# A change to a kernel

A Trainium2 kernel in raw Bass. Each change is traced through the code before it is run; then its result is given, and at the end why.

## The inputs

From the reference program:

~~~python
D_MODEL = 1024
BATCH = 1
SEQ = 1024
DEPTH = 2
N_EVEN = (DEPTH + 1) // 2
N_ODD = DEPTH // 2
MLA_HEADS = 8
MLA_NOPE = 64
MLA_ROPE = 32
MLA_V = 64
MLA_Q_RANK = 256
MLA_KV_RANK = 128
MLA_COLS = MLA_Q_RANK + MLA_KV_RANK + MLA_ROPE
MLA_SCALE = (MLA_NOPE + MLA_ROPE) ** -0.5
Q_BLOCK = 128
GDN_HEADS = 8
GDN_DK = 64
GDN_DV = 64
GDN_CONV = 4
GDN_CHUNK = 64
GDN_QKV = GDN_HEADS * (2 * GDN_DK + GDN_DV)
GDN_COLS = GDN_QKV + 2 * GDN_HEADS + GDN_HEADS * GDN_DV
HY_IN = MLA_COLS + GDN_COLS
HY_MIX = MLA_HEADS * MLA_V + GDN_HEADS * GDN_DV
RET_HEADS = 8
RET_DK = D_MODEL // RET_HEADS
RET_DV = 2 * D_MODEL // RET_HEADS
RET_CHUNK = 128
RET_IN = RET_HEADS * (2 * RET_DK + 2 * RET_DV)
RET_MIX = RET_HEADS * RET_DV
N_GROUPS = 4
EXPERTS_PER_GROUP = 8
N_EXPERTS = N_GROUPS * EXPERTS_PER_GROUP
TOP_K_IN_GROUP = 2
EXPERT_FF = 512
MOE_BLOCK = 128
ROPE_BASE = 10000.0
LN_EPS = 1e-5
RMS_EPS = 1e-6
DEEPNORM_ALPHA = (2.0 * DEPTH) ** 0.25
N_MOD = 6
~~~

The reference program's inputs, by name, type and shape:

~~~text
x: float32 [1, 1024, 1024]
c: float32 [1, 1024]
positions: int32 [1, 1024]
ada_w: float32 [2, 1024, 6144]
ada_b: float32 [2, 6144]
ln_mix_g: float32 [2, 1024]
ln_mix_b: float32 [2, 1024]
ln_ffn_g: float32 [2, 1024]
ln_ffn_b: float32 [2, 1024]
hy_w_in: float32 [1, 1024, 2480]
mla_q_norm: float32 [1, 256]
mla_w_uq: float32 [1, 256, 768]
mla_kv_norm: float32 [1, 128]
mla_w_ukv: float32 [1, 128, 1024]
gdn_conv_w: float32 [1, 4, 1536]
gdn_a_log: float32 [1, 8]
gdn_dt_bias: float32 [1, 8]
gdn_norm: float32 [1, 64]
hy_w_out: float32 [1, 1024, 1024]
ret_w_in: float32 [1, 1024, 6144]
ret_gn_g: float32 [1, 2048]
ret_gn_b: float32 [1, 2048]
ret_w_out: float32 [1, 2048, 1024]
moe_w_group: float32 [2, 1024, 4]
moe_b_group: float32 [2, 4]
moe_w_expert: float32 [2, 1024, 32]
moe_b_expert: float32 [2, 32]
moe_w_gate: float32 [2, 32, 1024, 512]
moe_w_up: float32 [2, 32, 1024, 512]
moe_w_down: float32 [2, 32, 512, 1024]
~~~

## The kernel

This version passes the check below. Parts that the changes do not touch are left out, as marked.

~~~python
import math
from contextlib import ExitStack
import numpy as np
import concourse.bass as bass
from concourse import mybir
from concourse.alu_op_type import AluOpType as ALU
P = 128
D = 1024
T = 1024
NT = T // P
KD = D // P
DEPTH = 2
NMOD = 6
# ... lines 14 to 17 left out
HEADS = 8
# ... lines 19 to 23 left out
CONV = 4
QKV = HEADS * 3 * GD
CT = QKV // P
HY_IN = MLA_COLS + QKV + 2 * HEADS + HEADS * GD
RDK, RDV = 128, 256
# ... lines 29 to 49 left out
class Chain:
    def __init__(self, eng, sem, base=0):
        self.eng, self.sem, self.base, self.n = eng, sem, base, 0
    def mark(self, ins):
        ins.then_inc(self.sem, 1)
        self.n += 1
    def do(self, ins):
        self.mark(ins)
        self.eng.wait_ge(self.sem, self.base + self.n)
class Program:
    def __init__(self, nc, io):
        self.nc, self.io = nc, io
        self.keep = ExitStack()
        self.stages, self.left, self.cleared = 0, [], []
    def sb(self, ctx, name, shape, dt=F32):
        return ctx.enter_context(self.nc.sbuf_tensor(name, shape, dt))
    def ps(self, ctx, name, shape, dt=F32):
        return ctx.enter_context(self.nc.psum_tensor(name, shape, dt))
    def sems(self, ctx, tag, *names):
        while self.cleared and self.cleared[0][0] < self.stages:
            for h in self.cleared.pop(0)[1]:
                self.nc.release_semaphore(h)
        got = [self.nc.alloc_semaphore(f"{tag}_{n}") for n in names]
        ctx.callback(self.left.extend, got)
        return got
    def columns(self, t):
        return self.hT[:, :, t * P:(t + 1) * P]
    def keep_warm(self, pe, bank, n):
        for _ in range(n):
            pe.matmul(bank, self.ident[:, :], self.cos[:, :, :].rearrange("p t f -> p (t f)"), start=True, stop=True,
                      skip_group_check=True)
# ... lines 81 to 91 left out
        return ctx.enter_context(self.nc.Block(no_gpsimd_drain=True))
def ada_panel(io, v, kk):
    layer, m = v // NMOD, v % NMOD
    return io["ada_w"][layer, kk * P:(kk + 1) * P, m * D:(m + 1) * D]
def constants(g, x, hw):
    nc, io = g.nc, g.io
    k = g.keep
    g.ident = g.sb(k, "ident", [P, P])
    g.ones = g.sb(k, "ones", [P, P])
    g.upto = g.sb(k, "upto", [P, P])
    g.before = g.sb(k, "before", [P, P])
    g.future = g.sb(k, "future", [P, P])
    g.futureT = g.sb(k, "futureT", [P, P])
    g.cos = g.sb(k, "cos", [P, NT, NFREQ])
# ... lines 106 to 111 stand in the diff
    g.iota = g.sb(k, "iota", [P, P])
    g.tok = g.sb(k, "tok", [P, 2, NT])
    g.low_half = g.sb(k, "low_half", [P, 1])
    g.quarter = g.sb(k, "quarter", [P, 1])
    NV = DEPTH * NMOD * KD
    with ExitStack() as ctx:
        iota_i = g.sb(ctx, "iota_i", [P, P], I32)
        tok_i = g.sb(ctx, "tok_i", [P, NT], I32)
# ... lines 120 to 126 stand in the diff
        ang = g.sb(ctx, "ang", [P, NT, NFREQ])
        turn = g.sb(ctx, "turn", [P, NT, NFREQ])
        turn_i = g.sb(ctx, "turn_i", [P, NT, NFREQ], I32)
        wada = g.sb(ctx, "wada", [P, FIRST, KD, D])
        part = g.sb(ctx, "part", [P, D])
        pv = g.ps(ctx, "pv", [P, 512])
        pm = g.ps(ctx, "pm", [P, 512])
        (vec_in, pos_in, consts, posf, angs, rope_arg, ropes, turned, colsok, cactok, added, freqs, parts,
         weighed) = g.sems(
            ctx, "c", "vec_in", "pos_in", "consts", "posf", "angs", "rope_arg", "ropes", "turned", "colsok", "cactok",
            "added", "freqs", "parts", "weighed")
        w_in = g.sems(ctx, "c", *[f"w_in{i}" for i in range(FIRST * KD)])
        block = g.stage(ctx)
        @block.sync
        def _(sp):
            sp.dma_start(rows[NV:NV + KD, :], io["c"].rearrange("b (k p) -> (b k) p", p=P)).then_inc(vec_in, 16)
            sp.dma_start(rows[0:NV, :], io["ada_b"].rearrange("l (n p) -> (l n) p", p=P)).then_inc(vec_in, 16)
# ... lines 144 to 150 stand in the diff
            for t in range(NT):
                sp.dma_start(g.xin[:, t, :], x[t * P:(t + 1) * P, :]).then_inc(g.x_in, 16)
            hw.loads(sp, io)
        @block.gpsimd
        def _(pool):
            with nc.allow_non_contiguous_dma(reason="1024 positions, once"):
                pool.dma_start(pos_i[:, :], io["positions"].rearrange("b (t p) -> p (b t)", p=P)).then_inc(pos_in, 16)
            ch = Chain(pool, consts)
# ... lines 159 to 180 left out
            ch.mark(pool.tensor_scalar(g.tok[:, 1, :], g.tok[:, 0, :], float(T), None, ALU.add))
            ch.do(pool.tensor_scalar(g.low_half[:, :], g.tok[:, 0, 0:1], P // 2 + 0.5, None, ALU.is_gt))
            ch.mark(pool.tensor_scalar(g.quarter[:, :], g.tok[:, 0, 0:1], REST + 0.5, None, ALU.is_gt))
            ch.do(pool.tensor_scalar(last[:, :], g.tok[:, 0, 0:1], CAP + 0.5, None, ALU.is_gt))
            ch.do(pool.tensor_tensor(g.quarter[:, :], g.quarter[:, :], g.low_half[:, :], ALU.add))
            ch.do(pool.tensor_tensor(g.quarter[:, :], g.quarter[:, :], last[:, :], ALU.add))
# ... lines 187 to 196 stand in the diff
                for n in range(KD):
                    mm = pe.matmul(pm[:, n:n + 1], wada[:, 0, kk, n * P:(n + 1) * P], g.cact[:, kk:kk + 1],
                                   start=(kk == 0 and n == 0), stop=(kk == KD - 1), skip_group_check=True)
            mm.then_inc(weighed, 1)
            pe.wait_ge(parts, KD)
            for n in range(KD):
                mm = pe.matmul(pm[:, KD + n:KD + n + 1], part[:, n * P:(n + 1) * P], g.ones[:, 0:1],
                               start=True, stop=True, skip_group_check=True)
# ... lines 205 to 207 left out
        C2 = float(np.float32(TWO_PI - C1))
        C3 = float(TWO_PI - C1 - C2)
        @block.vector
# ... lines 211 to 217 stand in the diff
            dve.wait_ge(freqs, NFREQ)
            for t in range(NT):
                ch.mark(dve.tensor_scalar(ang[:, t, :], freq[:, :], pos[:, t:t + 1], None, ALU.mult))
# ... lines 221 to 233 left out
            ch = Chain(dve, parts)
            for kk in range(KD):
                dve.wait_ge(w_in[KD + kk], 16)
                if kk == 0:
                    ch.do(dve.tensor_scalar(part[:, :], wada[:, 1, kk, :], g.cact[:, kk:kk + 1], None, ALU.mult))
                else:
                    ch.do(dve.scalar_tensor_tensor(out=part[:, :], in0=wada[:, 1, kk, :],
# ... lines 241 to 247 stand in the diff
            dve.wait_ge(added, 1)
            dve.tensor_scalar(g.mod[:, 0, 1, :], g.mod[:, 0, 1, :], 1.0, None, ALU.add).then_inc(added, 1)
        @block.scalar
        def _(act):
            act.wait_ge(colsok, 1)
            act.activation(g.cact[:, :], g.cols[:, NV:NV + KD], ACT.Silu).then_inc(cactok, 1)
            for n, table in enumerate((g.sin, g.cos)):
                act.wait_ge(rope_arg, n + 1)
                act.activation(table[:, :, :], table[:, :, :], ACT.Sin).then_inc(ropes, 1)
# ... lines 257 to 267 stand in the diff
                pe.wait_ge(out, t)
            for j in range(4):
                kk = 4 * half + j
                mm = pe.transpose(self.pt[half][:, j * P:(j + 1) * P], z[:, kk * P:(kk + 1) * P], self.g.ident[:, :])
# ... lines 272 to 277 stand in the diff
        ins.then_inc(self.act_out, 1)
    def vector(self, dve, t, out):
        dve.wait_ge(self.turned, 2 * t + 2)
        for kk in range(4, 8):
            ins = dve.tensor_scalar(out[:, kk, :], self.pt[1][:, (kk - 4) * P:(kk - 3) * P],
                                    self.scale[:, kk:kk + 1], self.shift[:, kk:kk + 1], ALU.mult, ALU.add)
        ins.then_inc(self.dve_out, 1)
# ... lines 285 to 287 left out
        tiles = [Turn(g, ctx, f"{tag}{i}", layer, which) for i in range(2)]
# ... lines 289 to 302 left out
def bc(ap, shape):
    return ap.to_broadcast(list(shape))
class GatedDelta:
    def __init__(self, g, ctx):
        sb = lambda name, shape: g.sb(ctx, "gd_" + name, shape)
        self.qkvT = sb("qkvT", [P, CT, T])
        self.beta = sb("beta", [P, NT, HEADS])
        self.gcol = sb("gcol", [P, NT, HEADS])
        self.ek = sb("ek", [P, NT, HEADS])
        self.egs = sb("egs", [P, NT, HEADS // 2])
        self.rows_dram = g.nc.dram_tensor("gd_rows", [NT * HEADS, P], F32).ap()
        self.inv_dram = [[g.nc.dram_tensor(f"gd_inv{k}{u}", [P, HEADS * 64], F32).ap() for u in range(2)] for k in range(2)]
        self.low_dram = [g.nc.dram_tensor(f"gd_low{u}", [64, 256], F32).ap() for u in range(2)]
class ConvolveWeights:
    def __init__(self, g, ctx):
        self.w = [ctx.enter_context(g.nc.sbuf_tensor(f"gc_w{u}", [P, KD, P], F32, side="right")) for u in range(2)]
        self.w_in = g.sems(ctx, "gc", "w_in0", "w_in1")
        self.cols = g.io["hy_w_in"][0].rearrange("(k p) n -> p k n", p=P)[:, :, MLA_COLS:MLA_COLS + QKV]
    def load(self, sp, m):
        sp.dma_start(self.w[m % 2][:, :, :], self.cols[:, :, m * P:(m + 1) * P]).then_inc(self.w_in[m % 2], 16)
def gdn_convolve(g, o, d, cw):
    nc, io = g.nc, g.io
    H = HEADS
    NQK = 2 * H * GD // P
    with ExitStack() as ctx:
# ... lines 328 to 330 left out
        rn = [g.sb(ctx, f"gc_rn{u}", [P, T]) for u in range(2)]
# ... lines 332 to 338 left out
        rows = g.sb(ctx, "gc_rows", [NT * H, P])
# ... lines 340 to 346 left out
        added, weighed, modded, modone, ffn_turned, ffn_kept = g.sems(
            ctx, "gc", "added", "weighed", "modded", "modone", "ffn_turned", "ffn_kept")
        land_in = g.sems(ctx, "gc", *[f"land_in{i}" for i in range(LAND)])
# ... lines 350 to 352 left out
        (proj, taps, made, squared, ssd, lnd, rnd, normed, vec_in, pre_a, pre_b, pre_c, lad, cums, colsd, lastd, ekd, egd,
         turned, rowsd, rows_out, gained, blanked, cleared) = g.sems(
            ctx, "gc", *"proj taps made squared ssd lnd rnd normed vec_in pre_a pre_b pre_c lad cums colsd lastd ekd egd "
            "turned rowsd rows_out gained blanked cleared".split())
        convd = g.sems(ctx, "gc", "convd0", "convd1")
        silud = g.sems(ctx, "gc", "silud0", "silud1")
# ... lines 359 to 361 left out
        def _(sp):
            sp.dma_start(dtb[:, :], io["gdn_dt_bias"].partition_broadcast(P)).then_inc(vec_in, 16)
            sp.dma_start(alog[:, :], io["gdn_a_log"].partition_broadcast(P)).then_inc(vec_in, 16)
# ... lines 365 to 401 left out
        def _(pe):
            def sums(m):
# ... lines 404 to 442 left out
        def _(dve):
# ... lines 444 to 463 left out
            def conv(m):
# ... lines 465 to 471 left out
                for back in range(1, CONV):
                    ins = dve.scalar_tensor_tensor(out=a[:, back:], in0=x[:, 0:T - back],
# ... lines 474 to 556 left out
class HybridWeights:
    def __init__(self, g, ctx):
        self.NA = MLA_COLS + 2 * HEADS
        right = lambda name, n: ctx.enter_context(g.nc.sbuf_tensor("hi_" + name, [P, KD, n], F32, side="right"))
        self.wa, self.wg = right("wa", self.NA), right("wg", HEADS * GD)
        self.w_in, self.gate_w_in = g.sems(ctx, "hi", "w_in", "gate_w_in")
# ... lines 563 to 569 left out
def hybrid_inputs(g, o, hw):
    nc, io = g.nc, g.io
# ... lines 572 to 574 left out
    with ExitStack() as ctx:
# ... lines 576 to 580 left out
        sums = [latT[:, i, :] for i in range(2)]
# ... lines 582 to 688 left out
        def _(act):
# ... lines 690 to 702 left out
            for n, (part, half) in enumerate(GROUPS):
                act.wait_ge(latTd, n + 1)
                gain = g.qnorm[:, part:part + 1] if part < 2 else g.kvnorm
                act.activation(latT[:, part, half * 512:(half + 1) * 512], pa[n % 2][:, :], ACT.Copy,
                               scale=gain).then_inc(latTok, 1)
# ... lines 708 to 714 left out
        def _(dve):
# ... lines 716 to 761 left out
            for t in range(NT):
                dve.wait_ge(qd, t + 1)
                for c0, heads in ((0, range(0, 5)), (512, range(5, 8))):
# ... lines 765 to 769 left out
                    last = Chain(dve, qrope, ch.n)
# ... lines 771 to 774 left out
def attention(g, o, cw):
    nc, io = g.nc, g.io
# ... lines 777 to 783 left out
    halves = [ITEMS[n][1] // 4 + 1 for n in range(NI)]
    halves_before = [sum(halves[:n]) for n in range(NI + 1)]
    with ExitStack() as ctx:
# ... lines 787 to 800 left out
        (krok, prepd, kept, qfirst, scored, maxed, probs, turned, pTok, pv, invd, normed, mixd) = g.sems(
            ctx, "at", "krok", "prepd", "kept", "qfirst", "scored", "maxed", "probs", "turned", "pTok",
            "pv", "invd", "normed", "mixd")
# ... lines 804 to 881 left out
        def _(act):
            def keep(m, j):
                bank = piece_bank(m, j)
                act.wait_ge(prepd, m * PIECES + j + 1)
                if j < 2:
                    cols = slice(j * 512, (j + 1) * 512)
# ... lines 888 to 893 left out
            def exps(n):
# ... lines 895 to 898 left out
                act.activation(p[n % 2][:, 0:(i + 1) * P], sc[n % 2][:, 0:(i + 1) * P], ACT.Exp,
                               bias=nmax[:, n:n + 1], scale=1.0, accum_out=tot[:, n:n + 1]).then_inc(probs, 1)
# ... lines 901 to 962 left out
def delta_rule(g, o, d):
# ... lines 964 to 966 left out
    with ExitStack() as ctx:
        sb = lambda name, shape, dt=F32: g.sb(ctx, "dr_" + name, shape, dt)
# ... lines 969 to 985 left out
        bank = [g.ps(ctx, f"dr_b{i}", [P, 512]) for i in range(8)]
# ... lines 987 to 989 left out
        S = dict(zip(names, g.sems(ctx, "dr", *names)))
# ... lines 991 to 995 left out
        col = lambda ap, n: bc(ap.unsqueeze(2), [n, H, 64])
# ... lines 997 to 999 left out
        def part(h):
# ... lines 1001 to 1129 left out
        def _(pe):
# ... lines 1131 to 1178 left out
            def tokens(b):
# ... lines 1180 to 1191 left out
            def solved_values(r):
                wait("xd", 2 * r + 2)
                wait("s12d", r + 1)
                for h in range(H):
                    for i in range(2):
                        q = slice(64 * i, 64 * i + 64)
                        mm = pe.matmul(bank[7][q, h * GD:(h + 1) * GD], SF[r % 2][:, h, q], x[:, h, :], start=True, stop=True,
                                       skip_group_check=True)
# ... lines 1200 to 1336 left out
        def _(dve):
# ... lines 1338 to 1368 left out
            def key_products(b):
# ... lines 1370 to 1375 left out
                for i in range(2):
                    for m in range(H // 2):
                        h = 2 * m + i
                        ins = dve.scalar_tensor_tensor(out=LT[b % 3][:, h, :], in0=bank[4 + i][:, m * C:(m + 1) * C],
# ... lines 1380 to 1382 left out
            def carried(r):
                wait("kvm", r + 1)
                for m in range(H // 2):
                    ins = dve.scalar_tensor_tensor(out=state[:, m, :], in0=state[:, m, :], scalar=d.egs[:, r, m:m + 1],
# ... lines 1387 to 1401 left out
            def output_norm(r):
# ... lines 1403 to 1406 left out
                for i in range(2):
                    for m in range(H // 2):
                        h = 2 * m + i
                        ins = dve.scalar_tensor_tensor(out=y[r % 2][:, h, :], in0=bank[1 + 2 * i][:, m * GD:(m + 1) * GD],
                                                       scalar=ors[:, h:h + 1], in1=gate[:, h, :], op0=ALU.mult, op1=ALU.mult)
                    ins.then_inc(S["yd"], 1)
            def differences(c):
                dve.wait_ge(grow_in[c % 2], 16 * (c // 2 + 1))
                for h in range(H):
                    ins = dve.scalar_tensor_tensor(out=dec[c % 2][:, h, :], in0=dec[c % 2][:, h, :],
# ... lines 1417 to 1446 left out
class Hybrid:
    def __init__(self, g, ctx):
        self.mixT = g.sb(ctx, "mixT0", [P, KD, T])
        self.ab = g.sb(ctx, "gdn_ab", [P, NT, 2 * HEADS])
        self.gate = g.sb(ctx, "gdn_gate", [P, NT, HEADS * GD])
        self.ffn_rows = g.sb(ctx, "ffn1_rows", [2 * KD, P])
        self.ffn_dram = g.nc.dram_tensor("ffn1_rows_dram", [2, D], F32).ap()
        self.ffn_out, self.ffn_in = g.sems(ctx, "ffn1", "out", "in")
# ... lines 1455 to 1457 left out
    def attention_inputs(self, g, ctx):
        self.latT = g.sb(ctx, "latT", [P, 3, T])
        self.wk = g.sb(ctx, "at_wk", [P, HEADS, NOPE])
        self.wk_in, = g.sems(ctx, "at", "wk_in")
# ... lines 1462 to 1464 left out
class ResidualNorm:
    def __init__(self, g, ctx, tag, x_dram, out_dram, layer, gate, gain, bias, NX, NZ, turn):
        self.NX, self.NZ, self.turn = NX, NZ, turn
        self.g, self.x_dram, self.out_dram = g, x_dram, out_dram
        self.gain_row, self.bias_row = gain, bias
        self.gate = g.mod[:, layer, gate, :]
        sb = lambda name, shape: g.sb(ctx, f"{tag}_{name}", shape)
        self.gate_b = sb("gate_b", [P, D])
        self.gain_b = sb("gain_b", [P, D])
        self.bias_b = sb("bias_b", [P, D])
# ... lines 1475 to 1485 stand in the diff
    def load_rows(self, sp):
        sp.dma_start(self.gain_b[:, :], self.gain_row.partition_broadcast(P)).then_inc(self.S["rows"], 16)
        sp.dma_start(self.bias_b[:, :], self.bias_row.partition_broadcast(P)).then_inc(self.S["rows"], 16)
    def load_x(self, sp, t):
        if t >= self.NX:
            sp.wait_ge(self.S["zsum"], t - self.NX + 1)
# ... lines 1492 to 1498 stand in the diff
        for t in range(NT + 3):
            if t < NT:
                self.load_x(sp, t)
# ... lines 1502 to 1505 left out
        for i in range(self.NZ):
            sp.wait_ge(self.stored[i], 16 * len(range(i, NT, self.NZ)))
    def gate_diag(self, dve):
        for kk in range(KD):
            dve.tensor_scalar(self.diag[:, kk, :], self.g.ident[:, :], self.gate[:, kk:kk + 1], None, ALU.mult)\
                .then_inc(self.S["diagd"], 1)
    def gate_rows(self, pe, banks):
        pe.wait_ge(self.S["diagd"], KD)
        for half in range(2):
            mm = pe.matmul(banks[:, half * 512:(half + 1) * 512], self.g.ones[:, :],
                           self.diag[:, 4 * half:4 * half + 4, :], start=True, stop=True)
        mm.then_inc(self.S["gated"], 1)
    def gate_copy(self, act, banks):
# ... lines 1519 to 1532 stand in the diff
            dve.wait_ge(S["gatec"], 1)
        if t >= self.NZ:
            dve.wait_ge(self.stored[t % self.NZ], 16 * (t // self.NZ))
            dve.wait_ge(self.turn.turned, 2 * (t - self.NZ + 1))
        dve.tensor_tensor(z[:, :], y, self.gate_b[:, :], ALU.mult).then_inc(S["zmul"], 1)
        dve.wait_ge(S["zmul"], t + 1)
        dve.wait_ge(self.x_in[t % self.NX], 16 * (t // self.NX + 1))
        dve.scalar_tensor_tensor(out=z[:, :], in0=self.x[t % self.NX][:, :], scalar=ALPHA, in1=z[:, :], op0=ALU.mult,
# ... lines 1541 to 1549 stand in the diff
        S, r = self.S, self.rstd[:, t:t + 1]
        dve.wait_ge(S["rooted"], t + 1)
        dve.reciprocal(r, r).then_inc(S["rstdd"], 1)
# ... lines 1553 to 1584 stand in the diff
        self.g, self.io, self.layer = g, g.io, layer
        right = lambda name, shape: ctx.enter_context(g.nc.sbuf_tensor(f"{tag}_{name}", shape, F32, side="right"))
        self.w, self.bias = right("w", [P, KD, self.N]), right("bias", [P, self.N])
        self.L = right("L", [P, NT, self.N])
        self.w_in, self.b_in, self.sums, self.copied, self.back, self.done = g.sems(
            ctx, tag, "w_in", "b_in", "sums", "copied", "back", "done")
    def loads(self, sp):
        io, layer = self.io, self.layer
        sp.dma_start(self.bias[:, 0:NG], io["moe_b_group"][layer].partition_broadcast(P)).then_inc(self.b_in, 16)
        sp.dma_start(self.bias[:, NG:self.N], io["moe_b_expert"][layer].partition_broadcast(P)).then_inc(self.b_in, 16)
        with self.g.nc.allow_non_contiguous_dma(reason="the group logits' weights, 16 bytes a row"):
            sp.dma_start(self.w[:, :, 0:NG], io["moe_w_group"][layer].rearrange("(k p) n -> p k n", p=P))\
# ... lines 1597 to 1643 stand in the diff
            return mixT[:, kk, t * P:(t + 1) * P] if mix_dram is None else tiles[:, t, kk, :]
        @block.sync
        def _(sp):
# ... lines 1647 to 1655 left out
        def _(pe):
# ... lines 1657 to 1659 left out
            for t in range(NT):
                if t == 2:
                    pe.wait_ge(rn.S["gatec"], 1)
                if t >= 3:
                    pe.wait_ge(rn.S["zmul"], t - 2)
                if mix_dram is not None:
                    pe.wait_ge(tile_in[t], 16)
                for kk in range(nk):
                    for half in range(2):
                        if t == 0 and half == 0 and kk % 4 == 0:
                            pe.wait_ge(w_in[kk // 4], 16)
                        mm = pe.matmul(py[t % 3][:, half * 512:(half + 1) * 512], rows_of(kk, t),
                                       ws[:, kk, half * 512:(half + 1) * 512], start=(kk == 0), stop=(kk == nk - 1))
                mm.then_inc(proj, 1)
# ... lines 1674 to 1693 stand in the diff
            if mix_dram is not None:
                act.wait_ge(w_in[nk // 4 - 1], 16)
# ... lines 1696 to 1705 stand in the diff
                rn.pool(pool, t)
class RetentionWeights:
    def __init__(self, g, ctx):
        self.w = [ctx.enter_context(g.nc.sbuf_tensor(f"ret_w{u}", [P, KD, 2 * RDK + 2 * RDV], F32, side="right"))
                  for u in range(2)]
        self.w_in = g.sems(ctx, "ret", "w_in0", "w_in1")
        w_dram = g.io["ret_w_in"][0].rearrange("(k p) n -> p k n", p=P)
        self.parts = []
        at = off = 0
        for width in (RDK, RDK, RDV, RDV):
            cols = w_dram[:, :, at:at + HEADS * width].rearrange("p k (h n) -> p k h n", n=width)
            self.parts.append((off, width, cols))
            at += HEADS * width
            off += width
    def load(self, sp, h):
        for off, width, cols in self.parts:
            sp.dma_start(self.w[h % 2][:, :, off:off + width], cols[:, :, h, :]).then_inc(self.w_in[h % 2], 16)
# ... lines 1723 to 1725 left out
def retention(g, mix_dram, rw):
    nc, io = g.nc, g.io
# ... lines 1728 to 1736 left out
    with ExitStack() as ctx:
        sb = lambda name, shape, dt=F32: g.sb(ctx, f"ret_{name}", shape, dt)
# ... lines 1739 to 1741 left out
        gain = sb("gain", [P, HEADS, RDV])
        bias = sb("bias", [P, HEADS, RDV])
        place_i = sb("place_i", [P, 1], I32)
        place = sb("place", [P, 1])
# ... lines 1746 to 1748 left out
        two = sb("two", [P, HW])
# ... lines 1750 to 1759 left out
        stats = [sb(f"stats{i}", [P, 6]) for i in range(2)]
        mv = [sb(f"mv{i}", [P, 2]) for i in range(2)]
# ... lines 1762 to 1769 left out
        S = dict(zip(names, g.sems(ctx, "ret", *names)))
        stored = g.sems(ctx, "ret", *[f"stored{i}" for i in range(4)])
        block = g.stage(ctx)
        before = lambda s: max(s, 0)
        after = lambda s: s + 1
        def left(p, upper):
            return g.hT[:, KH:KD, (2 * p + upper) * P:(2 * p + upper + 1) * P]
        def first(p, upper):
# ... lines 1778 to 1830 left out
                pool.tensor_tensor(zb, zb, gain[:, h, :], ALU.mult).then_inc(S["gained"], 1)
                pool.wait_ge(S["gained"], 3 * s + 1)
                pool.tensor_tensor(zb, zb, bias[:, h, :], ALU.add).then_inc(S["gained"], 1)
                pool.wait_ge(S["gained"], 3 * s + 2)
                pool.wait_ge(S["gated"], after(s))
                pool.tensor_tensor(zb, zb, proj[s % 4][:, G0:W], ALU.mult).then_inc(S["gained"], 1)
# ... lines 1837 to 1956 left out
        def _(act):
# ... lines 1958 to 1964 left out
            def take(s):
# ... lines 1966 to 1975 left out
                for i in range(2):
                    ins = act.activation(qk[s % 2][:, i, :], src[:, i * RDK:(i + 1) * RDK], ACT.Copy,
                                         scale=decay[:, i, h:h + 1])
# ... lines 1979 to 2123 left out
class Routing:
    def __init__(self, g, ctx, tag):
        self.weight = g.sb(ctx, f"{tag}_weight", [P, NT, 2])
        self.gate = g.sb(ctx, f"{tag}_gate", [P, D // 2])
        self.gate4 = g.sb(ctx, f"{tag}_gate4", [P, D // 4])
        self.xg = [g.sb(ctx, f"{tag}_xg{u}", [P, D]) for u in range(UNIT)]
        self.x_in = g.sems(ctx, tag, *[f"x_in{u}" for u in range(UNIT)])
        self.dest = g.sb(ctx, f"{tag}_dest", [P, 2, NBLK], I32)
        self.token = g.sb(ctx, f"{tag}_token", [P, NBLK + UNIT], I32)
        self.full = g.sb(ctx, f"{tag}_full", [1, NBLK], I32)
        self.expert = g.sb(ctx, f"{tag}_expert", [1, NBLK], I32)
        self.used = g.sb(ctx, f"{tag}_used", [1, 2], I32)
def route(g, tag, r, layer, ew, L, x_dram):
    nc, io = g.nc, g.io
    BIG = 99.0
    NH = 4
    with ExitStack() as ctx:
        sb = lambda name, shape, dt=F32: g.sb(ctx, f"{tag}_{name}", shape, dt)
# ... lines 2142 to 2144 left out
        diag = sb("diag", [P, KD, P])
        gm, gs, gi, m1, m2, ex, tw = (sb(n, [P, NT]) for n in "gm gs gi m1 m2 ex tw".split())
        first = sb("first", [P, 2, NT])
# ... lines 2148 to 2156 left out
        nb, cum, zero, more = (sb(n, [P, NE]) for n in "nb cum zero more".split())
# ... lines 2158 to 2177 left out
        S = dict(zip(names, g.sems(ctx, tag, *names)))
# ... lines 2179 to 2200 left out
        def _(pe):
# ... lines 2202 to 2223 left out
            for c in range(2):
                pe.matmul(pl[c * LOW:(c + 1) * LOW, 0:NBLK], g.ident[:, 0:LOW], pairf[:, :], start=True, stop=True,
                          skip_group_check=True)
# ... lines 2227 to 2317 left out
            dve.tensor_copy(pairT[:, :], pkT[:, :]).then_inc(S["copied"], 1)
# ... lines 2319 to 2326 left out
            dve.tensor_copy(r.token[:, :], tokf[:, :]).then_inc(S["tokens"], 1)
# ... lines 2328 to 2337 left out
class ExpertWeights:
    def __init__(self, g, ctx, tag, layer):
        io = g.io
        self.gu = [g.sb(ctx, f"{tag}_gu{u}", [P, 2, KD, FF]) for u in range(UNIT)]
        self.d = [g.sb(ctx, f"{tag}_d{u}", [P, FF // P, D]) for u in range(UNIT)]
        self.gu_in = g.sems(ctx, tag, *[f"gu_in{u}" for u in range(UNIT)])
        self.d_in = g.sems(ctx, tag, *[f"d_in{u}" for u in range(UNIT)])
        self.gate_w = io["moe_w_gate"][layer].rearrange("e (p k) f -> e p k f", p=P)
        self.up_w = io["moe_w_up"][layer].rearrange("e (p k) f -> e p k f", p=P)
        self.down_w = io["moe_w_down"][layer].rearrange("e (h p j) n -> e h p j n", p=P, j=2)
    def load_gu(self, sp, u, e):
        one = lambda ap: ap.rearrange("a p k n -> (a p) k n")
# ... lines 2350 to 2365 left out
def experts(g, tag, r, ew, x_dram, y_dram, layer):
    nc, io = g.nc, g.io
# ... lines 2368 to 2370 left out
    shift, scale = g.ffn_mod[:, layer, 0, :], g.ffn_mod[:, layer, 1, :]
    with ExitStack() as ctx:
        sb = lambda name, shape, dt=F32: g.sb(ctx, f"{tag}_{name}", shape, dt)
# ... lines 2374 to 2388 left out
        S = dict(zip(names, g.sems(ctx, tag, *names)))
# ... lines 2390 to 2447 left out
        def _(pool):
# ... lines 2449 to 2467 left out
            halves = y_dram.rearrange("r (c n) -> (r c) n", c=2)
# ... lines 2469 to 2506 left out
        def _(pe):
# ... lines 2508 to 2534 left out
            def hid_turn(n):
# ... lines 2536 to 2540 left out
                for j in range(2):
                    for c in range(2):
                        part = slice(c * 64, (c + 1) * 64)
                        mm = pe.matmul(ph[part, 4 * LOW + j * 2 * REST:4 * LOW + (j + 1) * 2 * REST],
                                       hid[1][part, j:FQ:2], g.ident[part, part], start=True, stop=True,
                                       skip_group_check=True)
                mm.then_inc(S["ht"], 1)
            def down_low(u):
                for k in range(KF):
                    for h in range(2):
                        mm = pe.matmul(pd[0][h * LOW:(h + 1) * LOW, :], hidT_low[:, k % 2, k // 2, :],
                                       ew.d[u][:, k, h * DH:(h + 1) * DH], start=(k == 0), stop=(k == KF - 1),
                                       skip_group_check=True)
# ... lines 2554 to 2705 left out
def combine(g, tag, r, y_dram, x_dram, out_dram, layer, ahead=None):
    nc, io = g.nc, g.io
    NR, NB = 4, 3
    with ExitStack() as ctx:
        sb = lambda name, shape: g.sb(ctx, f"{tag}_{name}", shape)
        gain_b, bias_b = sb("gain_b", [P, D]), sb("bias_b", [P, D])
        x = [sb(f"x{b}", [P, D]) for b in range(NR)]
        rows = [[sb(f"r{k}_{b}", [P, D]) for b in range(NR)] for k in range(2)]
# ... lines 2714 to 2716 left out
        stats = sb("stats", [P, NT, 2, 6])
        mv, rstd, nmr = sb("mv", [P, NT, 2]), sb("rstd", [P, NT]), sb("nmr", [P, NT])
        py = [g.ps(ctx, f"{tag}_py{i}", [P, D]) for i in range(NB)]
        turn = Turn(g, ctx, f"{tag}t", layer + 1, 0) if ahead else None
        names = "vec_in weighed summed stat moments rooted rstdd nmrd normed gained done".split()
        S = dict(zip(names, g.sems(ctx, tag, *names)))
# ... lines 2723 to 2778 left out
                    dve.tensor_scalar(rstd[:, t:t + 1], mv[:, t, 1:2], LN_EPS, None, ALU.add).then_inc(S["moments"], 1)
# ... lines 2780 to 2792 left out
                    dve.tensor_tensor(z[t % NR][:, :], z[t % NR][:, :], gain_b[:, :], ALU.mult).then_inc(S["gained"], 1)
# ... lines 2794 to 2817 left out
                pool.tensor_tensor(z[t % NR][:, :], z[t % NR][:, :], bias_b[:, :], ALU.add).then_inc(S["done"], 1)
# ... lines 2819 to 2822 left out
def moe(g, tag, x_dram, out_dram, layer, logits, router, following=None):
# ... lines 2824 to 2834 left out
    g.hT = ctx.enter_context(g.nc.sbuf_tensor(f"hT_{tag}", [P, KD, T], F32, side="right"))
# ... lines 2836 to 2895 left out
    arrays, io = {}, {}
# ... lines 2897 to 2899 left out
        io[name] = nc.dram_tensor(f"in_{name}_dram", a.shape, _mybir.dt.from_np(a.dtype), kind="ExternalInput").ap()
# ... lines 2901 to 2904 left out
~~~

## The check

Each version is built for the chip and then run in the instruction-level simulator with its race detector on. The run must end, and the outputs must be finite and agree with the reference within bounds. A version can fail by a data race, a semaphore race, a deadlock, NaN or inf, wrong values, a read of memory that it has not written, or a refusal by the build. The simulator fills memory that was never written with NaN and refuses most reads of bytes that still belong to an earlier tile.

## Change 1, to the kernel above

~~~diff
--- before.py
+++ after.py
@@ -106,6 +106,7 @@
     g.sin = g.sb(k, "sin", [P, NT, NFREQ])
     g.cols = g.sb(k, "cols", [P, P])
     g.convw = g.sb(k, "convw", [P, CONV, CT])
+    g.ln = g.sb(k, "ln", [P, 6, KD])
     g.mod = g.sb(k, "mod", [P, DEPTH, NMOD, KD])
     g.ffn_mod = g.sb(k, "ffn_mod", [P, DEPTH, 2, KD])
     g.cact = g.sb(k, "cact", [P, KD])
@@ -120,7 +121,8 @@
         last = g.sb(ctx, "last_quarter", [P, 1])
         counted, = g.sems(ctx, "c", "counted")
         rows = g.sb(ctx, "rows", [P, P])
-        crow = g.sb(ctx, "crow", [CONV * CT, P])
+        NC = CONV * CT
+        crow = g.sb(ctx, "crow", [NC + 6 * KD, P])
         pos_i = g.sb(ctx, "pos_i", [P, NT], I32)
         pos = g.sb(ctx, "pos", [P, NT])
         freq = g.sb(ctx, "freq", [P, NFREQ])
@@ -144,7 +146,13 @@
             sp.dma_start(rows[NV + KD:NV + KD + 2, :],
                          io["mla_q_norm"].rearrange("a (k p) -> (a k) p", p=P)).then_inc(vec_in, 16)
             sp.dma_start(rows[NV + KD + 2:NV + KD + 3, :], io["mla_kv_norm"]).then_inc(vec_in, 16)
-            sp.dma_start(crow[:, :], io["gdn_conv_w"].rearrange("a j (m p) -> (a j m) p", p=P)).then_inc(vec_in, 16)
+            sp.dma_start(crow[0:NC, :], io["gdn_conv_w"].rearrange("a j (m p) -> (a j m) p", p=P)).then_inc(vec_in, 16)
+            for n, name in enumerate(("ln_mix_g", "ln_mix_b")):
+                sp.dma_start(crow[NC + 2 * n * KD:NC + (2 * n + 2) * KD, :],
+                             io[name].rearrange("l (k p) -> (l k) p", p=P)).then_inc(vec_in, 16)
+            for n, name in enumerate(("ln_ffn_g", "ln_ffn_b")):
+                sp.dma_start(crow[NC + (4 + n) * KD:NC + (5 + n) * KD, :],
+                             io[name][0:1].rearrange("l (k p) -> (l k) p", p=P)).then_inc(vec_in, 16)
             for kk in range(KD):
                 for v in range(FIRST):
                     sp.dma_start(wada[:, v, kk, :], ada_panel(io, v, kk)).then_inc(w_in[v * KD + kk], 16)
@@ -187,10 +195,10 @@
         @block.tensor
         def _(pe):
             pe.wait_ge(consts, 9)
-            pe.wait_ge(vec_in, 5 * 16)
+            pe.wait_ge(vec_in, 9 * 16)
             pe.transpose(pv[:, 0:NV + KD + 3], rows[0:NV + KD + 3, :], g.ident[0:NV + KD + 3, 0:NV + KD + 3])\
                 .then_inc(turned, 1)
-            pe.transpose(pv[:, P:P + CONV * CT], crow[:, :], g.ident[0:CONV * CT, 0:CONV * CT]).then_inc(turned, 1)
+            pe.transpose(pv[:, P:P + NC + 6 * KD], crow[:, :], g.ident[0:NC + 6 * KD, 0:NC + 6 * KD]).then_inc(turned, 1)
             pe.wait_ge(cactok, 1)
             for kk in range(KD):
                 pe.wait_ge(w_in[kk], 16)
@@ -211,7 +219,8 @@
         def _(dve):
             dve.wait_ge(turned, 2)
             dve.tensor_copy(g.cols[:, 0:NV + KD + 3], pv[:, 0:NV + KD + 3]).then_inc(colsok, 1)
-            dve.tensor_copy(g.convw[:, :, :], pv[:, P:P + CONV * CT]).then_inc(colsok, 1)
+            dve.tensor_copy(g.convw[:, :, :], pv[:, P:P + NC]).then_inc(colsok, 1)
+            dve.tensor_copy(g.ln[:, :, :], pv[:, P + NC:P + NC + 6 * KD]).then_inc(colsok, 1)
             dve.wait_ge(pos_in, 16)
             ch = Chain(dve, angs)
             ch.do(dve.tensor_copy(pos[:, :], pos_i[:, :]))
@@ -241,7 +250,7 @@
                                                    scalar=g.cact[:, kk:kk + 1], in1=part[:, :],
                                                    op0=ALU.mult, op1=ALU.add))
             dve.wait_ge(weighed, FIRST)
-            dve.wait_ge(colsok, 2)
+            dve.wait_ge(colsok, 3)
             mod_flat = g.mod[:, :, :, :].rearrange("p l m k -> p (l m k)")
             dve.tensor_tensor(mod_flat[:, 0:FIRST * KD], pm[:, 0:FIRST * KD], g.cols[:, 0:FIRST * KD], ALU.add)\
                 .then_inc(added, 1)
@@ -257,11 +266,23 @@
     g.qnorm = g.cols[:, NV + KD:NV + KD + 2]
     g.kvnorm = g.cols[:, NV + KD + 2:NV + KD + 3]
 class Turn:
-    def __init__(self, g, ctx, tag, layer, which):
-        self.g = g
+    def __init__(self, g, ctx, tag, layer, which, norm=None):
+        self.g, self.norm = g, norm
         self.pt = [g.ps(ctx, f"{tag}_pt{i}", [P, 512]) for i in range(2)]
         self.turned, self.act_out, self.dve_out = g.sems(ctx, tag, "turned", "act_out", "dve_out")
         self.shift, self.scale = g.mod[:, layer, 3 * which, :], g.mod[:, layer, 3 * which + 1, :]
+        if norm:
+            self.plain = self.shift, self.scale
+            self.folded, = g.sems(ctx, tag, "folded")
+            self.scale = g.sb(ctx, f"{tag}_scale", [P, KD])[:, :]
+            self.shift = g.sb(ctx, f"{tag}_shift", [P, KD])[:, :]
+    def fold(self, dve):
+        shift, scale = self.plain
+        gain, bias = (self.g.ln[:, n, :] for n in self.norm)
+        ch = Chain(dve, self.folded)
+        ch.mark(dve.tensor_tensor(self.scale, gain, scale, ALU.mult))
+        ch.do(dve.tensor_tensor(self.shift, bias, scale, ALU.mult))
+        ch.do(dve.tensor_tensor(self.shift, self.shift, shift, ALU.add))
     def tensor(self, pe, t, z):
         for half, out in enumerate((self.act_out, self.dve_out)):
             if t:
@@ -272,6 +293,8 @@
             mm.then_inc(self.turned, 1)
     def scalar(self, act, t, out):
         act.wait_ge(self.turned, 2 * t + 1)
+        if self.norm and t == 0:
+            act.wait_ge(self.folded, 3)
         for kk in range(4):
             ins = act.activation(out[:, kk, :], self.pt[0][:, kk * P:(kk + 1) * P], ACT.Identity,
                                  bias=self.shift[:, kk:kk + 1], scale=self.scale[:, kk:kk + 1])
@@ -1475,11 +1498,11 @@
         self.diag = sb("diag", [P, KD, P])
         self.x = [sb(f"x{i}", [P, D]) for i in range(self.NX)]
         self.z = [sb(f"z{i}", [P, D]) for i in range(self.NZ)]
-        self.stats = sb("stats", [P, NT, 2, 6])
+        self.stats = sb("stats", [P, 2, 2, 6])
         self.mv = sb("mv", [P, NT, 2])
         self.rstd = sb("rstd", [P, NT])
         self.nmr = sb("nmr", [P, NT])
-        names = "rows diagd gated gatec zmul zsum stat moments rooted rstdd nmrd normed gained done".split()
+        names = "rows diagd gated gatec zmul zsum stat moments rooted rstdd nmrd normed gained gained_right done".split()
         self.S = dict(zip(names, g.sems(ctx, tag, *names)))
         self.x_in = g.sems(ctx, tag, *[f"x_in{i}" for i in range(self.NX)])
         self.stored = g.sems(ctx, tag, *[f"stored{i}" for i in range(self.NZ)])
@@ -1492,7 +1515,7 @@
         sp.dma_start(self.x[t % self.NX][:, :], self.x_dram[t * P:(t + 1) * P, :])\
             .then_inc(self.x_in[t % self.NX], 16)
     def store(self, sp, t):
-        sp.wait_ge(self.S["done"], t + 1)
+        sp.wait_ge(self.S["done"], t + 1 if t < NT - 1 else NT + 1)
         sp.dma_start(self.out_dram[t * P:(t + 1) * P, :], self.z[t % self.NZ][:, :])\
             .then_inc(self.stored[t % self.NZ], 16)
     def traffic(self, sp):
@@ -1519,14 +1542,15 @@
         act.wait_ge(self.S["gated"], 1)
         act.copy(self.gate_b[:, :], banks[:, :]).then_inc(self.S["gatec"], 1)
     def vector(self, dve, ready, y):
+        self.turn.fold(dve)
         for t in range(NT):
             dve.wait_ge(ready, t + 1)
             self.sum_and_moments(dve, t, y[t % len(y)][:, :])
             self.inverse_root(dve, t)
-            self.apply_gain(dve, t)
             if t:
                 self.turn.vector(dve, t - 1, self.g.columns(t - 1))
         self.turn.vector(dve, NT - 1, self.g.columns(NT - 1))
+        self.finish_rows(dve, NT - 1, slice(512, D), 32)
     def sum_and_moments(self, dve, t, y):
         S, z = self.S, self.z[t % self.NZ]
         if t == 0:
@@ -1541,9 +1565,9 @@
                                  op1=ALU.add).then_inc(S["zsum"], 1)
         dve.wait_ge(S["zsum"], t + 1)
         for half in range(2):
-            dve.bn_stats(self.stats[:, t, half, :], z[:, half * 512:(half + 1) * 512]).then_inc(S["stat"], 1)
+            dve.bn_stats(self.stats[:, t % 2, half, :], z[:, half * 512:(half + 1) * 512]).then_inc(S["stat"], 1)
         dve.wait_ge(S["stat"], 2 * t + 2)
-        dve.bn_aggr(self.mv[:, t, :], self.stats[:, t, :, :].rearrange("p a b -> p (a b)")).then_inc(S["moments"], 1)
+        dve.bn_aggr(self.mv[:, t, :], self.stats[:, t % 2, :, :].rearrange("p a b -> p (a b)")).then_inc(S["moments"], 1)
         dve.wait_ge(S["moments"], 2 * t + 1)
         dve.tensor_scalar(self.rstd[:, t:t + 1], self.mv[:, t, 1:2], LN_EPS, None, ALU.add).then_inc(S["moments"], 1)
     def inverse_root(self, dve, t):
@@ -1553,32 +1577,31 @@
         dve.wait_ge(S["rstdd"], t + 1)
         dve.scalar_tensor_tensor(out=self.nmr[:, t:t + 1], in0=self.mv[:, t, 0:1], scalar=-1.0, in1=r,
                                  op0=ALU.mult, op1=ALU.mult).then_inc(S["nmrd"], 1)
-    def apply_gain(self, dve, t):
+    def finish_rows(self, eng, t, cols, loaded):
         S, z = self.S, self.z[t % self.NZ]
-        if t == 0:
-            dve.wait_ge(S["rows"], 32)
-        dve.wait_ge(S["normed"], t + 1)
-        dve.tensor_tensor(z[:, :], z[:, :], self.gain_b[:, :], ALU.mult).then_inc(S["gained"], 1)
+        if loaded:
+            eng.wait_ge(S["rows"], loaded)
+        eng.wait_ge(self.turn.turned, 2 * t + 2)
+        done = S["gained" if cols.start == 0 else "gained_right"]
+        eng.tensor_tensor(z[:, cols], z[:, cols], self.gain_b[:, cols], ALU.mult).then_inc(done, 1)
+        eng.wait_ge(done, t + 1 if cols.start == 0 else 1)
+        eng.tensor_tensor(z[:, cols], z[:, cols], self.bias_b[:, cols], ALU.add).then_inc(S["done"], 1)
     def scalar(self, act):
         S = self.S
         for t in range(NT):
             z = self.z[t % self.NZ]
+            if t:
+                self.turn.scalar(act, t - 1, self.g.columns(t - 1))
             act.wait_ge(S["moments"], 2 * t + 2)
             act.activation(self.rstd[:, t:t + 1], self.rstd[:, t:t + 1], ACT.Sqrt).then_inc(S["rooted"], 1)
             act.wait_ge(S["nmrd"], t + 1)
             act.activation(z[:, :], z[:, :], ACT.Identity, bias=self.nmr[:, t:t + 1],
                            scale=self.rstd[:, t:t + 1]).then_inc(S["normed"], 1)
-            if t:
-                self.turn.scalar(act, t - 1, self.g.columns(t - 1))
     def tensor(self, pe, t):
-        pe.wait_ge(self.S["done"], t + 1)
+        pe.wait_ge(self.S["normed"], t + 1)
         self.turn.tensor(pe, t, self.z[t % self.NZ])
     def pool(self, pool, t):
-        S, z = self.S, self.z[t % self.NZ]
-        if t == 0:
-            pool.wait_ge(S["rows"], 32)
-        pool.wait_ge(S["gained"], t + 1)
-        pool.tensor_tensor(z[:, :], z[:, :], self.bias_b[:, :], ALU.add).then_inc(S["done"], 1)
+        self.finish_rows(pool, t, slice(0, D if t < NT - 1 else 512), 0 if t else 32)
 class Router:
     N = NG + NE
     def __init__(self, g, ctx, tag, layer):
@@ -1597,47 +1620,64 @@
                 .then_inc(self.w_in, 16)
             sp.dma_start(self.w[:, :, NG:self.N], io["moe_w_expert"][layer].rearrange("(k p) n -> p k n", p=P))\
                 .then_inc(self.w_in, 16)
-    def sum_tiles(self, pe, bank, first, last, turn):
-        if first == 0:
+    BATCHES = ((0, 2), (4, 1), (6, 1))
+    COLUMNS = (0, 512, 256)
+    def place(self, t):
+        for n, (first, count) in enumerate(self.BATCHES):
+            if first <= t < first + 2 * count:
+                h, i = divmod(t - first, count)
+                return 64 * h, self.COLUMNS[n] + i * P
+    def sum_batch(self, pe, n, bank, turn):
+        first, count = self.BATCHES[n]
+        if n == 0:
             pe.wait_ge(self.w_in, 32)
-        pe.wait_ge(turn.act_out, last)
-        pe.wait_ge(turn.dve_out, last)
-        cols = slice(first * P, last * P)
+        pe.wait_ge(turn.act_out, first + 2 * count)
+        pe.wait_ge(turn.dve_out, first + 2 * count)
         for kk in range(KD):
-            mm = pe.matmul(bank[0:self.N, cols], self.w[:, kk, :], self.g.hT[:, kk, cols], start=(kk == 0), stop=(kk == KD - 1))
+            for h in range(2):
+                row, col = self.place(first + h * count)
+                tokens = slice((first + h * count) * P, (first + (h + 1) * count) * P)
+                mm = pe.matmul(bank[row:row + self.N, col:col + count * P], self.w[:, kk, :], self.g.hT[:, kk, tokens],
+                               start=(kk == 0), stop=(kk == KD - 1), skip_group_check=True)
         mm.then_inc(self.sums, 1)
-    def copy_tiles(self, act, n, out, bank, first, last):
-        cols = slice(first * P, last * P)
-        act.wait_ge(self.sums, n)
-        act.copy(out[:, cols], bank[0:self.N, cols]).then_inc(self.copied, 1)
-    def turn_tiles(self, pe, n, bank, rows, first, last):
-        pe.wait_ge(self.copied, min(n, 3))
-        for t in range(first, last):
-            mm = pe.transpose(bank[:, t * self.N:(t + 1) * self.N], rows[:, t * P:(t + 1) * P],
-                              self.g.ident[0:self.N, 0:self.N])
+    def copy_half(self, eng, copy, n, h, rows, bank):
+        first, count = self.BATCHES[n]
+        row, col = self.place(first + h * count)
+        part, cols = slice(row, row + self.N), slice(col, col + count * P)
+        eng.wait_ge(self.sums, n + 1)
+        copy(rows[part, cols], bank[part, cols]).then_inc(self.copied, 1)
+    def turn_batch(self, pe, n, bank, rows):
+        first, count = self.BATCHES[n]
+        pe.wait_ge(self.copied, 2 * n + 2)
+        for t in range(first, first + 2 * count):
+            row, col = self.place(t)
+            part = slice(row, row + self.N)
+            mm = pe.matmul(bank[:, t * self.N:(t + 1) * self.N], rows[part, col:col + P], self.g.ident[part, part],
+                           start=True, stop=True, skip_group_check=True)
         mm.then_inc(self.back, 1)
-    def add_bias(self, dve, bank):
+    def add_bias(self, dve, bank, batches, first, last):
         dve.wait_ge(self.b_in, 32)
-        dve.wait_ge(self.back, 3)
-        dve.tensor_tensor(self.L[:, :, :], bank[:, 0:NT * self.N].rearrange("p (t n) -> p t n", n=self.N),
-                          bc(self.bias[:, :].unsqueeze(1), [P, NT, self.N]), ALU.add).then_inc(self.done, 1)
+        dve.wait_ge(self.back, batches)
+        dve.tensor_tensor(self.L[:, first:last, :],
+                          bank[:, first * self.N:last * self.N].rearrange("p (t n) -> p t n", n=self.N),
+                          bc(self.bias[:, :].unsqueeze(1), [P, last - first, self.N]), ALU.add).then_inc(self.done, 1)
 def mix_out(g, tag, mixT, nk, w, x_dram, out_dram, layer, router, mix_dram=None):
     nc, io = g.nc, g.io
     with ExitStack() as ctx:
         if mix_dram is not None:
             tiles = g.sb(ctx, f"{tag}_tiles", [P, NT, nk, P])
             tile_in = g.sems(ctx, tag, *[f"tile_in{t}" for t in range(NT)])
-        turn = Turn(g, ctx, f"{tag}t", layer, 1)
+        turn = Turn(g, ctx, f"{tag}t", layer, 1, norm=(layer, 2 + layer))
         rn = ResidualNorm(g, ctx, tag, x_dram, out_dram, layer, 2, io["ln_mix_g"][layer], io["ln_mix_b"][layer],
                           NX=16 // nk + 1, NZ=16 // nk + 2, turn=turn)
         ws = g.sb(ctx, f"{tag}_w", [P, nk, D])
         py = [g.ps(ctx, f"{tag}_py{i}", [P, D]) for i in range(3)]
-        logit_rows = rn.diag[0:router.N, :, :].rearrange("n k p -> n (k p)")
+        logit_rows = rn.diag[:, :, :].rearrange("n k p -> n (k p)")
         proj, = g.sems(ctx, tag, "proj")
         w_in = g.sems(ctx, tag, *[f"w_in{i}" for i in range(nk // 4)])
         block = g.stage(ctx)
         wr = w.rearrange("(k p) n -> p k n", p=P)
-        early, late = py[2], py[0]
+        early, late, back = py[2], py[0], py[1]
         def load_tile(eng, t):
             eng.dma_start(tiles[:, t, :, :].rearrange("p k c -> p (k c)"), mix_dram[t]).then_inc(tile_in[t], 16)
         def rows_of(kk, t):
@@ -1674,20 +1714,21 @@
                 if t:
                     rn.tensor(pe, t - 1)
             pe.wait_ge(rn.S["zmul"], NT - 2)
-            router.sum_tiles(pe, early, 0, 4, rn.turn)
-            router.sum_tiles(pe, early, 4, NT - 2, rn.turn)
+            router.sum_batch(pe, 0, early, rn.turn)
+            router.sum_batch(pe, 1, early, rn.turn)
             rn.tensor(pe, NT - 1)
-            pe.wait_ge(rn.S["zmul"], NT - 1)
-            router.sum_tiles(pe, late, NT - 2, NT - 1, rn.turn)
-            router.turn_tiles(pe, 1, py[0], logit_rows, 0, 4)
-            router.turn_tiles(pe, 2, py[0], logit_rows, 4, NT - 2)
-            router.sum_tiles(pe, late, NT - 1, NT, rn.turn)
-            router.turn_tiles(pe, 4, py[0], logit_rows, NT - 2, NT)
+            pe.wait_ge(rn.S["zmul"], NT)
+            router.turn_batch(pe, 0, back, logit_rows)
+            router.turn_batch(pe, 1, back, logit_rows)
+            router.sum_batch(pe, 2, late, rn.turn)
+            router.turn_batch(pe, 2, back, logit_rows)
         @block.vector
         def _(dve):
             rn.gate_diag(dve)
             rn.vector(dve, proj, py)
-            router.add_bias(dve, py[0])
+            router.add_bias(dve, back, 2, 0, NT - 2)
+            router.copy_half(dve, dve.tensor_copy, 2, 1, logit_rows, late)
+            router.add_bias(dve, back, 3, NT - 2, NT)
         @block.scalar
         def _(act):
             rn.gate_copy(act, py[2])
@@ -1696,10 +1737,11 @@
                 for t in range(2, NT):
                     load_tile(act, t)
             rn.scalar(act)
-            router.copy_tiles(act, 1, logit_rows, early, 0, 4)
-            router.copy_tiles(act, 2, logit_rows, early, 4, NT - 2)
+            for n in range(2):
+                for h in range(2):
+                    router.copy_half(act, act.copy, n, h, logit_rows, early)
             rn.turn.scalar(act, NT - 1, g.columns(NT - 1))
-            router.copy_tiles(act, 4, logit_rows, late, NT - 2, NT)
+            router.copy_half(act, act.copy, 2, 0, logit_rows, late)
         @block.gpsimd
         def _(pool):
             for t in range(NT):
~~~

### Trace

1. The hunks, in order.
- `constants`: new `g.ln` [128, 6, 8], 192 B per partition. `crow` grows to [96, 128], since NC = 4·12 = 48 and 6·8 = 48 more rows are added. There are four more DMAs on `vec_in`, the second transpose is wider, a third DVE copy increments `colsok`, and its wait becomes 3.
- `Turn`: optional `norm`, `fold`, semaphore `folded`, and a private scale and shift.
- `ResidualNorm`: `stats` holds two slots, `gained_right` is new, and `store` has a new `done` threshold. `apply_gain` is gone. `finish_rows` runs on Pool, and on DVE for half of tile 7. PE waits on `normed` instead of `done`.
- `Router`: batches sit at partitions 0 and 64, matmuls replace transposes, and `copied` and `done` take more increments.
- `mix_out`: `back = py[1]`, all 128 partitions of `diag` serve as logit rows, and the last batch is copied by both ACT and DVE.

2. Do the new rows land where `g.ln` expects them? `ln_mix_g` fills rows 48..63, `ln_mix_b` 64..79, and the two FFN rows 80..87 and 88..95. All 96 rows are written. The transpose writes `pv` columns 128..223 of one bank. Index 0/1 is the mix gain of layer 0/1 and index 2/3 the bias, which agrees with `norm=(layer, 2 + layer)`. There were five DMAs on `vec_in` and now there are nine, against `9 * 16`. `colsok` has three increments, all from DVE in order, so the ACT wait for 1 still means the first copy.

3. Is the fold right and ordered? The old result is (n·gain + bias)·scale + shift; the new one is n·(gain·scale) + (bias·scale + shift). `ch.mark` makes 1, the first `do` waits for 2, and the second waits for 3, so the in-place add reads a finished `self.shift`. ACT waits for `folded` 3 before its first read, and DVE has waited for it itself.

4. `stats[:, t % 2]`: tile 2 rewrites slot 0, last read by `bn_aggr` of tile 0. DVE passed `moments` ≥ 1 after that read, so the reuse is ordered.

5. Is `z` safe now that PE reads it before gain and bias? ACT normalizes and increments `normed`; PE waits for t+1; Pool multiplies only after `turned` reaches 2t+2. DVE reuses a slot after `stored` and `turned`. For tile 7, Pool takes columns 0..511 and DVE 512..1023, which are disjoint. Each engine waits for its own multiply before the add.

6. Can the new order cycle? At t=0 DVE needs `rooted` 1, and ACT has no turn before it. At t=3 in the nk=16 case (NZ=3), DVE needs tile 0 stored. That needs Pool 0, which needs `turned` 2, which PE gives in its loop trip t=1 after `normed` 1. At t=7 ACT turns tile 6 first, using PE's transpose after proj 8. PE's tile 7 then needs `normed` 8, `act_out` 7 and `dve_out` 7, all of which come in trip 7. No cycle appears in the printed lines.

7. Who increments `done`, and what do its waits mean? Pool gives p0..p6 and p7 (left half); DVE gives d7 (right half), nine in all. `store` for tile 7 waits for 9, which needs every one. `store` for tile 6 waits for 7 and intends p0..p6. Is d7 ordered after p6? Before d7, DVE waits on `rows` 32, `turned` 16 and `gained_right` 1. `turned` 16 comes from PE, whose `rn.tensor` now waits on `normed`, `act_out` and `dve_out`, which ACT and DVE give. The slot wait of tile 7 covers tile 3 with NZ=4 (nk=8), and tile 4 with NZ=3 (nk=16). So p0..p3 or p0..p4 precede d7, and no printed wait brings p5 or p6 before it.

8. Carry that through. Suppose Pool is still adding bias to tile 6, so `done` = 6. PE has transposed tile 7, DVE finishes the right half, and d7 makes `done` 7. SP's `wait_ge(done, 7)` passes and the DMA reads tile 6's `z` under Pool's add. The wait can be met by p6 or by d7. The removed `pe.wait_ge(self.S["done"], t + 1)` was what tied PE, and through it DVE, to Pool. The fault holds for both calls of `mix_out`, though in usual timing p6 may well come first.

9. Does `copied` share that fault? ACT gives 1..4, then ACT and DVE give one each for batch 2. Both of the latter wait for `sums` 3, and PE issues batch 2's sums after `turn_batch(1)` has waited for `copied` 4. Waits for 2 and 4 are therefore met only by ACT, and 6 needs all. This one is clean.

10. PSUM placement of the sums: N=36. Batch 0 is at partitions 0..35 and 64..99, columns 0..255; batch 1 is at column 512, the second bank; batch 2 is in `late` at column 256. The interleaved `start=True` groups of h=0 and h=1 occupy quadrants 0–1 and 2–3, so neither clears the other's bits. ACT and DVE read `late` in different quadrants. `early` was freed by `zmul` 6, and `late` and `back` by `zmul` 8. SBUF columns 0..255, 512..639 and 256..383 do not overlap.

11. `turn_batch` writes `bank[:, t*36...]`, all 128 partitions of bank 0 of py[1]. Tiles 0 and 1 contract partitions 0..35, tiles 2 and 3 contract 64..99. These are different row tiles writing one bank back to back, with no wait between them. The PSUM page of the Trainium skill says that two TensorE writes from different row tiles into one bank and quadrant can raise a collision. By contrast, `hid_turn` keeps output partitions equal to the contracted ones. This is a second hazard, of the bank-conflict kind; whether the simulator models it is not shown.

12. DVE's first `add_bias` reads columns 0..215 of that bank after `back` 2. PE's batch 2 write waits for `copied` 6, which needs DVE's copy, queued behind the bias add. DVE is strict FIFO, so those two do not meet. The second `add_bias` waits for `back` 3.

13. Weighing: arithmetic, layout, buffer reuse and progress hold. Two faults stand. The `done` semaphore has unordered increments from Pool and DVE around the threshold 7, which is a property of the program on every schedule. The row-tile writes into one bank depend on overlap and on modelling. The forecast is a semaphore race on `done`, with the bank conflict as the runner-up and a pass possible if the detector judges only the order that occurs.

Verdict before the run: it fails with a semaphore race (chance of passing: 32 in 100).

### Result

The version failed with a data race.

~~~text
PsumBankConflict: PSUM bank conflict (core 0): PE WRITE(mo0_py1) and the earlier PE WRITE(mo0_py1) both use PSUM bank 4, partitions 0-31, and nothing orders them: the earlier instruction is PE instruction #3246 and engine PE is only synchronized with PE instructions through #3220. PSUM collision: two Tensor Engine matmuls from different row tiles (stationary operands at SBUF partitions 0 and 64, tiling mode 64x128) write the same PSUM bank quadrant (partitions 0-127 and 0-127) without ordering. The PE array runs different row tiles of one tiling mode concurrently; on trn2 this is NRT error 1004 (PSUM_COLLISION) at 4 or more fp32 columns per matmul and silently wrong sums at 1-2 columns.
Prior Instruction I-8328 :  PE Matmult out=[dt.float32@mo0_py1_set+36:[[1024, 128], [1, 36]]] in=[dt.float32@ident_set:[[128, 36], [1, 36]], dt.float32@mo0_diag_set+128:[[1024, 36], [1, 128]]] start_tensor_calc=True stop_tensor_calc=True tile_size=(64, 128) tile_position=(0, 0) 
Current Instruction I-8329 :  PE Matmult out=[dt.float32@mo0_py1_set+72:[[1024, 128], [1, 36]]] in=[dt.float32@ident_set+8256:[[128, 36], [1, 36]], dt.float32@mo0_diag_set+65536:[[1024, 36], [1, 128]]] start_tensor_calc=True stop_tensor_calc=True tile_size=(64, 128) tile_position=(64, 0) 
~~~

## Trying a fix

Step 11 names this fault: in `turn_batch`, I-8328 (tile_position (0, 0)) and I-8329 ((64, 0)) write bank 4 of `mo0_py1` unordered. PE must wait on `back` at every row-tile change. Step 8's `done` race is mended too: DVE's half gets its own count.

~~~diff
--- before.py
+++ after.py
@@ -1516,5 +1516,7 @@
             .then_inc(self.x_in[t % self.NX], 16)
     def store(self, sp, t):
-        sp.wait_ge(self.S["done"], t + 1 if t < NT - 1 else NT + 1)
+        sp.wait_ge(self.S["done"], t + 1)
+        if t == NT - 1:
+            sp.wait_ge(self.S["gained_right"], 2)
         sp.dma_start(self.out_dram[t * P:(t + 1) * P, :], self.z[t % self.NZ][:, :])\
             .then_inc(self.stored[t % self.NZ], 16)
@@ -1586,5 +1588,6 @@
         eng.tensor_tensor(z[:, cols], z[:, cols], self.gain_b[:, cols], ALU.mult).then_inc(done, 1)
         eng.wait_ge(done, t + 1 if cols.start == 0 else 1)
-        eng.tensor_tensor(z[:, cols], z[:, cols], self.bias_b[:, cols], ALU.add).then_inc(S["done"], 1)
+        eng.tensor_tensor(z[:, cols], z[:, cols], self.bias_b[:, cols], ALU.add)\
+            .then_inc(S["done"] if cols.start == 0 else done, 1)
     def scalar(self, act):
         S = self.S
@@ -1650,13 +1653,15 @@
         first, count = self.BATCHES[n]
         pe.wait_ge(self.copied, 2 * n + 2)
-        for t in range(first, first + 2 * count):
-            row, col = self.place(t)
-            part = slice(row, row + self.N)
-            mm = pe.matmul(bank[:, t * self.N:(t + 1) * self.N], rows[part, col:col + P], self.g.ident[part, part],
-                           start=True, stop=True, skip_group_check=True)
-        mm.then_inc(self.back, 1)
+        for h in range(2):
+            for t in range(first + h * count, first + (h + 1) * count):
+                row, col = self.place(t)
+                part = slice(row, row + self.N)
+                mm = pe.matmul(bank[:, t * self.N:(t + 1) * self.N], rows[part, col:col + P], self.g.ident[part, part],
+                               start=True, stop=True, skip_group_check=True)
+            mm.then_inc(self.back, 1)
+            pe.wait_ge(self.back, 2 * n + h + 1)
     def add_bias(self, dve, bank, batches, first, last):
         dve.wait_ge(self.b_in, 32)
-        dve.wait_ge(self.back, batches)
+        dve.wait_ge(self.back, 2 * batches)
         dve.tensor_tensor(self.L[:, first:last, :],
                           bank[:, first * self.N:last * self.N].rearrange("p (t n) -> p t n", n=self.N),
~~~

Each half-batch now ends in a `back` increment that PE awaits, so row tiles 0 and 64 never overlap, also across batches. DVE waits for 4 and 6 of six ordered increments. `done` counts only Pool, and the last store also needs `gained_right` 2. No cycle arises, since PE waits only for its own issued matmuls. The remaining risk is a later fault that the first stopped run hid, such as a left-out reader of `done`. Chance of passing: 80 in 100.

The patched version passed the check.

The run passed (not run on a chip): the conflict is gone. It does not prove the `done` hunk, which no run tested alone. The patch cures the fault: every two neighbouring row tiles in the bank are now ordered. "PE must wait on `back` at every row-tile change" is too strong: a separate bank per row tile would also do. Two of the six waits are not needed for this bank. No matmul of the printed block follows the one that ends batch 2. After batch 1, `turn_batch` for batch 2 already waits for `copied` 6, which follows `sums` 3 from a PE matmul issued after all of batch 1's, and matmuls complete in program order.

## Why change 1 failed

The rule comes from the message and from the Trainium skill's page on PSUM: two TensorE writes from different row tiles of one tiling mode into one bank and quadrant collide when nothing orders them. Issue order does not separate them, and disjoint columns do not help.

Before the change, `turn_tiles` transposed `rows` of partitions 0..35 alone, so all its writes came from one row tile and queue order was enough. `place` moved half of the tiles to partition 64.

A chip would be harmed. Each matmul writes 36 fp32 columns, and the page measured error 1004 at 4 or more.

The trace in hindsight. Step 11 found the reported pattern: "These are different row tiles writing one bank back to back, with no wait between them." It then left open whether the simulator models this, and step 13 ranked it below the `done` race. The check's list does not name a PSUM bank conflict; the result shows that the simulator models it and counts it as a data race. Tiles 1 and 2 are adjacent in one PE loop, so every schedule has them unordered. Step 13's "depend on overlap and on modelling" is false for the ordering itself.

The `done` race of steps 7 and 8 holds by the printed lines, but was not reported, and no run tested it alone. It is also wider than stated, unless left-out lines of `traffic` or of the SP block order more. With NZ=3, d7 can make 6 with p5 missing, which releases the store of tile 5. With NZ=4 it can make 5 with p4 missing, which releases the store of tile 4. The patched version does not have it: DVE's last increment goes to `gained_right`, and `store` waits for 2 there before tile 7.

To carry over. When transposes are replaced by matmuls that contract different partition ranges, list for each matmul the row tile (start partition of its operands) and the output bank and quadrants. Two row tiles of one tiling mode in one bank and quadrant with no ordering between them are a fault even on one engine and at disjoint columns.
